# A change to a kernel

A Trainium2 kernel in raw Bass. Each change is traced through the code before it is run; then its result is given, and at the end why.

## The inputs

From the reference program:

~~~python
D_MODEL = 1024
BATCH = 1
SEQ = 512
DEPTH = 1
HEAD_DIM = 64
ATTN_SCALE = HEAD_DIM ** -0.5
SWA_Q_HEADS = 8
SWA_KV_HEADS = 2
SWA_GROUP = SWA_Q_HEADS // SWA_KV_HEADS
SWA_WINDOW = 128
SWA_BLOCK = 128
MOBA_HEADS = 8
MOBA_BLOCK = 256
MOBA_TOPK = 3
MOBA_Q_CHUNK = 32
NUM_BUCKETS = 32
MAX_EXACT = NUM_BUCKETS // 2
MAX_DISTANCE = 2048
N_ATTN_HEADS = SWA_Q_HEADS + MOBA_HEADS
SWA_Q_W = SWA_Q_HEADS * HEAD_DIM
SWA_KV_W = SWA_KV_HEADS * HEAD_DIM
MOBA_W = MOBA_HEADS * HEAD_DIM
N_BRANCHES = 2
IN_WIDTHS = (SWA_Q_W, SWA_KV_W, SWA_KV_W, MOBA_W, MOBA_W, MOBA_W, D_MODEL, D_MODEL)
IN_TOTAL = SWA_Q_W + 2 * SWA_KV_W + 3 * MOBA_W + N_BRANCHES * D_MODEL
D_FF = 4 * D_MODEL
N_MOD = 6
RMS_EPS = 1e-6
DEPTH_2 = 2
CHUNK = 64
N_A = DEPTH_2 // 2
N_B = DEPTH_2 - N_A
CONV_WIDTH = 3
N_HEADS = 16
HEAD_DIM_2 = D_MODEL // N_HEADS
D_FF_2 = -(-8 * D_MODEL // (3 * 256)) * 256
Q_BLOCK = 128
LN_EPS = 1e-5
DEEPNORM_ALPHA = (2.0 * DEPTH_2) ** 0.25
def setup_inputs(seed=0):
    out = dict(first_inputs(seed))
    for name, value in second_inputs(seed + 1).items():
        if name != "x":
            out[name + "_2"] = value
    return out
def setup_inputs(seed=0):
    import zlib
    import numpy as np
    out = dict(_drawn_inputs(seed))
    spreads = {}
    factors = {'norm1_g': 8.0,
     'norm2_g': 3.367,
     'attn_sinks': 64.0,
     'final_g': 2.922,
     'b_ada_2': 4.093,
     'w_ada_kv_2': 2.913,
     'b_ada_kv_2': 8.0,
     'w_k_2': 5.517,
     'w_f_2': 8.0,
     'b_f_2': 8.0,
     'attn_w_q_2': 5.52}
    for name, (base, spread) in spreads.items():
        noise = np.random.default_rng([zlib.crc32(name.encode()), seed]).standard_normal(out[name].shape)
        drawn = base * np.exp(spread * noise) if base else spread * noise
        out[name] = __import__('jax').numpy.asarray(drawn.astype(out[name].dtype))
    for name, factor in factors.items():
        out[name] = (out[name] * factor).astype(out[name].dtype)
    return out
~~~

## The kernel

This version passes the check below. Parts that the changes do not touch are left out, as marked.

~~~python
import math
from contextlib import ExitStack
import numpy as np
import concourse.bass as bass
from concourse import mybir
F = mybir.dt.float32
R = mybir.dt.float32r
ALU = mybir.AluOpType
ACT = mybir.ActivationFunctionType
P = 128
T = 512
D = 1024
KT = D // P
# ... lines 14 to 18 left out
QSCALE = 0.125
NW = 2
NRAW = 2
FF1 = 4096
# ... lines 23 to 33 left out
SKEW = P * 648
# ... lines 35 to 48 left out
    for col, dist, ok in [(m, 511 - m, 511 - m >= 0) for m in range(640)] + \
# ... lines 50 to 52 left out
class Bind:
    def matmul(self, *a, **k):
        return lambda e: e.matmul(*a, **k)
    def transpose(self, *a, **k):
        return lambda e: e.transpose(*a, **k)
    def activation(self, *a, **k):
        return lambda e: e.activation(*a, **k)
# ... lines 60 to 75 left out
    def dma(self, sem, *a, **k):
        return lambda e: e.dma_start(*a, **k).then_inc(sem, 16)
BIND = Bind()
class Engine:
    def __init__(self, sem, serial=False):
        self.sem, self.count, self.ops, self.seen, self.serial = sem, 0, [], {}, serial
    def put(self, waits, fn, inc=True):
        need = {}
        stack = [waits, self.last() if self.serial and self.count else None]
        while stack:
            w = stack.pop()
            if isinstance(w, list):
                stack.extend(w)
            elif w is not None:
                sem, value = w
                if value > self.seen.get(id(sem), 0):
                    self.seen[id(sem)] = value
                    need[id(sem)] = sem
        self.ops.append(([(s, self.seen[k]) for k, s in need.items()], fn(BIND), inc))
        if inc:
            self.count += 1
        return (self.sem, self.count)
    def last(self):
        return (self.sem, self.count)
    def replay(self, eng):
        for waits, fn, inc in self.ops:
            for sem, value in waits:
                eng.wait_ge(sem, value)
            ins = fn(eng)
            if inc:
                ins.then_inc(self.sem, 1)
class Buf:
    def __init__(self, ap, rel=None):
        self.ap, self.rel = ap, list(rel or [])
class Ring:
    def __init__(self, bufs):
        self.bufs, self.n = bufs, 0
    def next(self):
        self.n += 1
        return self.bufs[(self.n - 1) % len(self.bufs)]
class DmaSem:
    def __init__(self, sem):
        self.sem, self.count = sem, 0
def build(nc, a, out_t, scratch):
    ctx = ExitStack()
    with ctx:
        names = [0]
        def sb(stack, shape, dt):
            names[0] += 1
            return stack.enter_context(nc.sbuf_tensor(f"t{names[0]}", [P] + shape, dt))
        def semaphore(name):
            return ctx.enter_context(nc.semaphore(name))
        pe, act, dve, pool, sp = (Engine(semaphore(f"s_{n}"), n == "pool") for n in ("pe", "act", "dve", "pool", "sp"))
        ndma = [0]
        def dsem():
            ndma[0] += 1
            return DmaSem(semaphore(f"d{ndma[0]}"))
        stores = []
        def dma(ds, waits, dst, src):
            ds.count += 16
            s = ds.sem
            sp.put(waits, lambda e: e.dma(s, dst, src), inc=False)
            return (s, ds.count)
        def pool_dma(ds, waits, dst, src):
            ds.count += 16
            s = ds.sem
            pool.put(waits, lambda e: e.dma(s, dst, src), inc=False)
            return (s, ds.count)
        def barrier():
            return [e.last() for e in (pe, act, dve, pool)] + list(stores)
        psum = [Buf(ctx.enter_context(nc.psum_tensor(f"ps{i}", [P, T], F))) for i in range(8)]
        x_t = sb(ctx, [KT, T], F)
        raw = sb(ctx, [NRAW, 2048], F)
        WH = sb(ctx, [NW, 2048], R)
        WL = sb(ctx, [NW, 2048], R)
        H_t = sb(ctx, [2, KT, T], R)
        csb = sb(ctx, [D], F)
        vec = sb(ctx, [NV], F)
        mods = sb(ctx, [160], F)
        cst = sb(ctx, [NC], F)
# ... lines 156 to 161 stand in the diff
        hmask = cst[:, C_HEAD:C_HEAD + 16]
        zcol, rmse, lne = cols[:, 0:1], cols[:, 1:2], cols[:, 2:3]
        X = [Buf(x_t[:, k, :]) for k in range(KT)]
        xt = [[] for _ in range(KT)]
        d_c, d_v, d_x, d_cs, d_s = (dsem() for _ in range(5))
        t_cb = dma(d_cs, [], csb[:, :], a["c_b"])
        t_cst = pool_dma(d_c, [], cst[:, :], a["consts"])
# ... lines 169 to 174 stand in the diff
            for hf in range(2):
                k0 = 4 * hf
                xload[hf] = dma(dx[hf], waits, x_t[:, k0:k0 + 4, :],
                                a["x_t"][k0 * P:(k0 + 4) * P, :].rearrange("(kt p) n -> p kt n", p=P))
                for k in range(k0, k0 + 4):
                    xt[k] = [xload[hf]]
# ... lines 181 to 183 left out
        def plan_A(w, r0, c0, n):
            plan.extend(("A", w, r0 + 512 * s, c0) for s in range(n))
        def plan_B(w, c0):
            plan.append(("B", w, 0, c0))
# ... lines 188 to 195 left out
        for hf in range(2):
# ... lines 197 to 201 left out
        for hf in range(2):
# ... lines 203 to 207 left out
        def plan_ffn2(l):
            for f in range(5):
                if f == 4:
                    plan_B(f"gate{l}", 2560)
                    plan_B(f"up{l}", 2560)
                    plan.append(("C", f"down{l}", 2560, 0))
                plan_A(f"gate{l}", 0, 512 * f, 2)
                plan_A(f"up{l}", 0, 512 * f, 2)
                for hf in range(2):
                    plan_A(f"down{l}", 512 * f, 512 * hf, 1)
        for hf in range(2):
            for c0 in (1024, 2048, 0):
                plan_A("conv_w_in_2", 0, c0 + 512 * hf, 2)
        for hf in range(2):
            plan_A("conv_w_out_2", 0, 512 * hf, 2)
        plan_ffn2(0)
        for hf in range(2):
            plan_A("attn_w_q_2", 0, 512 * hf, 2)
# ... lines 226 to 233 stand in the diff
                self.ap, self.rel, self.sem, self.busy = ap, list(rel), dsem(), False
            def take(self):
                assert not self.busy
                self.busy = True
                return self
# ... lines 239 to 241 left out
        ada_sems = [DmaSem(semaphore(f"ada{i}")) for i in range(6)]
        ada_raws = []
        w_rel = [[] for _ in range(NW)]
        w_dma, w_conv = {}, {}
        state = {"dma": 0, "conv": 0, "take": 0}
        SHAPE = {"A": (4, 512), "B": (8, 256), "C": (2, 1024)}
        def slot_dma():
# ... lines 249 to 252 left out
            kt, nn = SHAPE[kind]
            r = raws[n % NRAW].take()
            src = a[w][r0:r0 + kt * P, c0:c0 + nn].rearrange("(kt p) n -> p kt n", p=P)
            dst = r.ap.rearrange("p (kt n) -> p kt n", kt=kt)
            w_dma[n] = (r, dma(r.sem, r.rel, dst, src))
            state["dma"] += 1
        pieces = []
        def conv_start(parts):
# ... lines 261 to 267 left out
            def piece(c):
                def go():
                    hi = act.put([landed, w_rel[b]], lambda e: e.activation(WH[:, b, c], r.ap[:, c], ACT.Copy))
                    lo = (pool if parts > 1 else dve).put([landed, hi, w_rel[b]], lambda e: e.tensor_tensor(
# ... lines 272 to 303 left out
        ada_rate, ada_credit = [1], [0]
        class Slot:
            pass
        def take(kind, w, r0, c0):
            n = state["take"]
            assert plan[n] == (kind, w, r0, c0), (plan[n], kind, w, r0, c0)
            ready_for(n)
            ahead(n + 1)
            ada_credit[0] += ada_rate[0]
            ada_step(int(ada_credit[0]))
            ada_credit[0] %= 1
            ada_load()
            state["take"] += 1
            s = Slot()
            kt, nn = SHAPE[kind]
            b = n % NW
            s.hi = WH[:, b, :].rearrange("p (kt n) -> p kt n", kt=kt)
            s.lo = WL[:, b, :].rearrange("p (kt n) -> p kt n", kt=kt)
            s.ready = w_conv.pop(n)
            s.b = b
            return s
        def release(s, ticket):
            w_rel[s.b] = [ticket]
        ada = []
        ada_pending = []
        cs_ready = [None]
        cs_last = [None]
        mod_raw = {}
        def ada_jobs(name, row0, nrows, col0, which):
# ... lines 333 to 350 stand in the diff
            ada_raws[:] = []
        def ada_load():
            while ada and not ada_hold[0]:
                free = [r for r in ada_raws if not r.busy]
                if not free:
                    return
                if ada[0][3] != cs_now[0]:
                    if ada_pending:
                        return
                    silu_c(dma(d_cs, [cs_last[0]], csb[:, :], a["c_b2"]))
                    cs_now[0] = ada[0][3]
# ... lines 362 to 368 stand in the diff
                r, landed, col = ada_pending.pop(0)
                t = None
                for i in range(2):
                    v = r.ap[:, i * D:(i + 1) * D]
                    t = dve.put([landed, cs_ready[0]], lambda e: e.tensor_tensor_reduce(
                        out=v, in0=v, in1=csb[:, :], scale=1.0, scalar=0.0, op0=ALU.mult, op1=ALU.add,
                        accum_out=mods[:, col + i:col + i + 1]))
                r.done([t])
                cs_last[0] = t
                mod_raw[col] = t
        def ada_until(col_end, col0):
            need = range(col0, col_end, 2)
            while not all(c in mod_raw for c in need):
                assert ada_pending or not ada_hold[0]
# ... lines 383 to 389 left out
        def mcol(v, k):
            return mods[:, v * 8 + k:v * 8 + k + 1]
        def vcol(name, k):
            return vec[:, VCOL[name] + k:VCOL[name] + k + 1]
        def mm3(bank, w_hi, w_lo, h_hi, h_lo, first, last, waits, inc):
            pe.put(waits, lambda e: e.matmul(bank, w_hi, h_hi, start=first, stop=False), inc=False)
            pe.put([], lambda e: e.matmul(bank, w_hi, h_lo, start=False, stop=False), inc=False)
            return pe.put([], lambda e: e.matmul(bank, w_lo, h_hi, start=False, stop=last), inc=inc)
        def gemm_A(w, r0, c0, nslots, rhs, bset, evac, last="i", mid=None):
            banks = [psum[4 * bset + i] for i in range(4)]
            done = [None] * 4
            def tile(sl, i, kt, first, final, waits):
                hi, lo, tk = rhs(kt)
                c = slice(i * P, (i + 1) * P)
                return mm3(banks[i].ap[:, :], sl.hi[:, kt % 4, c], sl.lo[:, kt % 4, c], hi, lo, first, final,
                           [sl.ready, tk, waits], final or (kt % 4 == 3 and i == 3))
            for s in range(nslots):
                sl = take("A", w, r0 + 512 * s, c0)
                final = s == nslots - 1
                ks = range(4 * s, 4 * s + 4)
                if final and last == "i":
                    for i in range(4):
                        for kt in ks:
                            done[i] = tile(sl, i, kt, kt == 0, kt == ks[3], banks[i].rel if kt == 0 else None)
                        if i == 3:
                            release(sl, done[3])
                        if i == 1 and mid:
                            mid()
                        evac(i, banks[i], done[i])
                else:
                    for kt in ks:
                        for i in range(4):
                            done[i] = tile(sl, i, kt, kt == 0, final and kt == ks[3], banks[i].rel if kt == 0 else None)
                    release(sl, done[3])
                    if final:
                        for i in range(4):
                            evac(i, banks[i], done[i])
        def gemm_B(w, c0, rhs, ring, evac):
            sl = take("B", w, 0, c0)
            for i in range(2):
                bank = ring.next()
                for kt in range(8):
                    hi, lo, tk = rhs(kt)
                    c = slice(i * P, (i + 1) * P)
                    t = mm3(bank.ap[:, :], sl.hi[:, kt, c], sl.lo[:, kt, c], hi, lo, kt == 0, kt == 7,
                            [sl.ready, tk, bank.rel if kt == 0 else None], kt == 7)
                    yield
                if i == 1:
                    release(sl, t)
                evac(i, bank, t)
        def gemm_V(w, c0, lhs, ring, evac):
            sl = take("B", w, 0, c0)
            for pair in range(2):
                bank = ring.next()
                for hf in range(2):
                    tok = slice((2 * pair + hf) * P, (2 * pair + hf + 1) * P)
                    o = bank.ap[:, 256 * hf:256 * hf + 256]
                    for kt in range(8):
                        hi, lo, tk = lhs(kt)
# ... lines 449 to 455 left out
        def run(gen):
            for _ in gen or ():
                pass
        def chain(*gens):
            for g in gens:
                yield from g
        def split(src, hi_ap, lo_ap, waits, hi_waits):
            hi = act.put([waits, hi_waits], lambda e: e.activation(hi_ap, src, ACT.Copy))
            lo = dve.put([waits, hi, hi_waits], lambda e: e.tensor_tensor(lo_ap, src, hi_ap.bitcast(F), ALU.subtract))
            return [hi, lo]
        col4 = cols[:, 56:64]
        col_rel = []
        class Norm:
            def __init__(self, stack, rel, layer, adder=dve):
                self.adder = adder
                self.ahead = adder is dve
                m = [Buf(sb(stack, [T], F)[:, :], rel) for _ in range(6)] if stack is not None else rel
                self.acc, self.rs, self.sq = m[0], m[1], Ring(m[2:4])
                self.tm = Ring(m[4:6])
                self.layer = layer
# ... lines 476 to 486 stand in the diff
            def add(self, k):
                if k or not self.layer:
                    self.sums(k)
            def sums(self, k):
                if self.layer:
                    if self.td is None:
                        self.td = pool.put([xt[k], self.dsum.rel], lambda e: e.tensor_copy(self.dsum.ap, X[k].ap))
                    else:
                        self.td = pool.put([xt[k], self.td], lambda e: e.tensor_tensor(
                            self.dsum.ap, self.dsum.ap, X[k].ap, ALU.add))
                if self.t is None:
                    self.t = act.put([xt[k], self.acc.rel], lambda e: e.activation(self.acc.ap, X[k].ap, ACT.Square))
                    return
                b = self.sq.next()
# ... lines 501 to 553 left out
        def modulated(nm, k, src, waits, A, B, cw, dst, rel):
# ... lines 555 to 557 left out
            hi = act.put([t, rel], lambda e: e.activation(dst[0][:, k, :], b.ap, ACT.Copy))
            def rest(tick):
                lo = dve.put([hi, rel], lambda e: e.tensor_tensor(
# ... lines 561 to 575 left out
        def rms_h(nm, w, A, B, t_rs=None):
# ... lines 577 to 588 left out
        def renorm(nm, eps, hs, xA, xB, xw, x_eng=None):
# ... lines 590 to 620 left out
        def residual(k, bank, tk, gate, w, nm=None):
            xt[k] = [dve.put([tk, xt[k], w], lambda e: e.scalar_tensor_tensor(
                out=X[k].ap, in0=bank.ap[:, :], scalar=gate, in1=X[k].ap, op0=ALU.mult, op1=ALU.add))]
            bank.rel = xt[k]
            if nm is not None:
                nm.add(k)
# ... lines 627 to 629 left out
        G_ring = Ring([psum[6], psum[7]])
# ... lines 631 to 633 left out
        def scores(h, ab):
            off = OFF[h.kind]
            st = ab.stats.next()
            sp_ = ab.sp.next()
# ... lines 638 to 641 left out
            for i in range(4):
                k0 = 0 if h.kind == "causal" else max(0, i - 1) * P
                n = (i + 1) * P - k0
                N = max(256, n)
# ... lines 646 to 651 stand in the diff
                         (h.q[0][:, tok], h.k[1][:, kr])]
                if h.extra:
                    pairs.append((h.extra[0][:, tok], h.extra[1][:, kr]))
                    w.append(h.extra[2])
# ... lines 656 to 661 left out
                t = dve.put([tk, h.bias_ready, sp_.rel, st.rel], lambda e: e.tensor_tensor_reduce(
                    out=piece, in0=bank.ap[:, 0:n], in1=bias, scale=1.0, scalar=LOW, op0=ALU.add, op1=ALU.max,
# ... lines 664 to 694 left out
        def weighted(h, ab, steps):
# ... lines 696 to 707 left out
            for step in steps:
                if step[0] == "t":
# ... lines 710 to 713 left out
                    for j in g:
                        for i in blocks[j]:
                            col = off[i] + (j * P if h.kind == "causal" else (j - max(0, i - 1)) * P)
                            tk = pe.put([h.norm[i], tb.rel if pos == 0 else None], lambda e, pos=pos, col=col: e.transpose(
                                tb.ap[:, pos:pos + P], sp_.ap[:, col:col + P], ident), inc=True)
                            pos += P
                    b0 = base[g[0]]
                    hi_ap, lo_ap = ab.pt[0][:, b0:b0 + pos], ab.pt[1][:, b0:b0 + pos]
                    tb.rel = split(tb.ap[:, 0:pos], hi_ap, lo_ap, [tk], ab.pt_rel[int(step[1])])
                    h.pt_ready[int(step[1])] = tb.rel
                    if g is groups[-1]:
                        sp_.rel = [tk]
                else:
                    j = int(step[1])
                    if j == 0:
                        h.bank = O_ring.next()
                    bank = h.bank
                    n = len(blocks[j]) * P
# ... lines 732 to 737 stand in the diff
                    pe.put([], lambda e, o=o, vh=vh, pl=pl: e.matmul(
                        o, vh, pl, start=False, stop=False, skip_group_check=True), inc=False)
                    tk = pe.put([], lambda e, o=o, vl=vl, ph=ph, j=j: e.matmul(
                        o, vl, ph, start=False, stop=j == 3, skip_group_check=True))
                    ab.pt_rel[need[j]] = [tk]
                    if j == 3:
                        r = slice(h.r0, h.r0 + 64)
                        h.out_ready = split(bank.ap[r, :], h.o[0][r, :], h.o[1][r, :], [tk], [h.s_done])
                        bank.rel = h.out_ready
# ... lines 747 to 752 left out
        def attend(heads, ab, gemm, quota):
            def fill(n):
                for _ in range(n):
                    next(gemm, None)
                    some_conv()
            def score_stream():
                for h in heads:
                    yield from scores(h, ab)
            stream = score_stream()
            count = [0, 0]
            def start(n):
                while count[0] < min(n, len(heads)):
                    heads[count[0]].start()
                    count[0] += 1
            def tiles(n):
                while count[1] < min(n, 4 * len(heads)):
                    next(stream)
                    count[1] += 1
                    start(count[1] // 4 + 2)
            gentle[0] = True
            start(2)
            for n in range(8):
                tiles(n + 1)
                fill(1)
            normalise(heads[0], ab)
            fill(1)
            for step in ("t0", "t1"):
                weighted(heads[0], ab, [step])
                fill(1)
# ... lines 782 to 788 stand in the diff
                    if step[0] != "+":
                        weighted(h, ab, [step])
                    elif nxt:
# ... lines 792 to 798 stand in the diff
            pass
        ada_jobs("ada_t", 0, 2048, 0, 0)
        ph = ExitStack()
        ada_memory(ph, 3, [])
        nm = Norm(ph, [], False, pool)
# ... lines 804 to 806 left out
        tb33 = sb(ph, [16], F)
        hot = sb(ph, [1024], F)
        rrow = sb(ph, [1024], F)
        d_t, d_r = dsem(), dsem()
        t_tab = pool_dma(d_t, [], tb33[0:32, :], a["rel_bias"])
# ... lines 812 to 833 left out
        for h0, c0, n in ((0, 640, 384), (8, 0, 640)):
            src = rrow[h0:h0 + 8, c0:c0 + n].unsqueeze(1).broadcast_to([8, P, n])
# ... lines 836 to 848 left out
        KV = [Buf(sb(ph, [6144], R), rel1) for _ in range(2)]
# ... lines 850 to 854 left out
        def zero_halves(b, rel):
            tks = []
            kv = k_view(b)
            for s in range(2):
                for odd in range(2):
                    r = slice(0, 64) if odd else slice(64, 128)
                    v = kv[r, s, odd::2, :].bitcast(F)
                    tks.append(pool.put(rel, lambda e, v=v: e.memset(v, 0.0)))
            return tks
        def attn_bufs(rel, pt):
            ab = AttnBufs()
# ... lines 866 to 872 left out
        ab = attn_bufs(rel1, pt_t)
        d_b = [dsem(), dsem()]
        nbias = [0]
        zeroed = [zero_halves(KV[i], rel1) for i in range(2)]
        def evac_q(dst, ready, t0, rel):
            def f(i, bank, tk):
                hi_ap, lo_ap = dst[:, 0, t0 + i, :], dst[:, 1, t0 + i, :]
                hi = act.put([tk, rel], lambda e: e.activation(hi_ap, bank.ap[:, :], ACT.Copy, scale=QSCALE))
                lo = dve.put([hi], lambda e: e.scalar_tensor_tensor(
# ... lines 882 to 894 left out
        def evac_v(b, ready):
            def f(pair, bank, tk):
                vv = v_view(b)
                src = bank.ap[:, :].rearrange("p (t n) -> p t n", t=2)
# ... lines 899 to 920 left out
        def bias_loader(h, table, n):
            def start():
# ... lines 923 to 926 left out
                src = bass.AP(tensor=skew.tensor, offset=table * SKEW + P - 1, ap=[[pitch, P], [1, n]])
# ... lines 928 to 939 left out
        def evac_kva(i, bank, tk):
# ... lines 941 to 950 left out
            src = tb.ap[:, :].rearrange("p (t n) -> p t n", t=4)
# ... lines 952 to 955 left out
        for n in range(8):
            t_, g = n % 4, n // 4
            h = Head()
            h.kind, h.extra, h.pt_ready, h.after = "swa", None, {}, lambda: None
            hd = t_ + 4 * g
# ... lines 961 to 978 left out
        def kv_gemm(g, wk, ck, wv, cv, rhs, buf):
            return chain(gemm_B(wk, ck, rhs, G_ring, evac_k(buf, kb_ready[g % 2])),
                         gemm_V(wv, cv, rhs, G_ring, evac_v(buf, vb_ready[g % 2])))
# ... lines 982 to 994 left out
        def evac_gate(i0):
            def f(i, bank, tk):
                b = sg_r.next()
                t = act.put([tk, b.rel], lambda e: e.activation(b.ap, bank.ap[:, :], ACT.Copy))
                bank.rel = [t]
                first_gate[i0 + i] = (b, t)
            return f
        moba = []
        for g in range(2):
            kv = KV[(g + 1) % 2]
            def make(h, n, g=g):
                h.start = bias_loader(h, 8 + 4 * g + n, 512)
            moba += group_heads(kv, zeroed[(g + 1) % 2], Qb, qb_ready, kb_ready[(g + 1) % 2],
                                vb_ready[(g + 1) % 2], 2 * g, make)
        free_kv(KV[1], moba[3])
        attend(wrap(swa + moba), ab, chain(
            gemm_B("w_in", 768, rhs_H, G_ring, evac_q(Qb, qb_ready, 0, rel1)),
            gemm_B("w_in", 1024, rhs_H, G_ring, evac_q(Qb, qb_ready, 2, rel1)),
# ... lines 1013 to 1019 stand in the diff
        ph.close()
        ph = ExitStack()
# ... lines 1022 to 1027 stand in the diff
        ada_jobs("ada2_0", 0, 6144, 48, 1)
        ada_jobs("adakv_t", 0, 2048, 144, 1)
        ada_jobs("ada2_1", 0, 6144, 96, 1)
        load_x(rel2)
        MGt = [None] * KT
        def rhs_of(t, ready):
            return lambda k: (t[:, 0, k, :], t[:, 1, k, :], ready[k])
        for hf in range(2):
            sgs, ms = [None] * 4, [None] * 4
            def evac_sig(i, bank, tk):
                b = sg_r.next()
# ... lines 1039 to 1048 left out
            def evac_yb(i, bank, tk):
# ... lines 1050 to 1058 left out
                MGt[k] = split(m.ap, MG[:, 0, k, :], MG[:, 1, k, :], [t], rel2)
                m.rel = MGt[k]
            if hf:
                gemm_A("w_in", 0, 2304 + 512 * hf, 2, rhs_H, 0, evac_sig)
# ... lines 1063 to 1065 left out
            gemm_A("w_branch_a", 0, 512 * hf, 1, rhs_of(Qa, oa_ready), 1, evac_ya)
            gemm_A("w_in", 0, 3328 + 512 * hf, 2, rhs_H, 0, evac_sig)
            gemm_A("w_branch_b", 0, 512 * hf, 1, rhs_of(Qb, ob_ready), 1, evac_yb)
        Hrel[0] = [pe.last()]
# ... lines 1070 to 1077 stand in the diff
                4 * hf + i, bank, tk, mcol(2, 4 * hf + i), t_g1, nm), "k" if hf == 0 else "i")
        rms_h(nm, [w2], cA, cB)
        ada_end()
        rel3 = barrier()
        ph.close()
        outer.close()
# ... lines 1084 to 1090 stand in the diff
        def mlp_in(f):
            act_t = AC[f % 2]
            ready = [None] * 4
            def evac(i, bank, tk):
                b = f_r.next()
                t = act.put([tk, b.rel], lambda e: e.activation(b.ap, bank.ap[:, :], ACT.Relu))
                bank.rel = [t]
                t = pool.put([t], lambda e: e.tensor_tensor(b.ap, b.ap, b.ap, ALU.mult))
                ready[i] = split(b.ap, act_t[:, 0, i, :], act_t[:, 1, i, :], [t], ac_rel[f % 2])
                b.rel = ready[i]
            gemm_A("w_mlp_in", 0, 512 * f, 2, rhs_H, 0, evac)
            return rhs_of(act_t, ready)
        def mods2(l, part, n):
            return mod_bias(48 + 48 * l + part, n, VCOL["b_ada_2"] + 48 * l + part)
        V0 = 6
        for f in range(FF1 // 512):
            r = mlp_in(f)
# ... lines 1108 to 1115 stand in the diff
                wz = dve.put([], lambda e: e.memset(cD, 0.0))
            for hf in range(2):
                gemm_A("w_mlp_out", 512 * f, 512 * hf, 1, r, hf if end else 1 - hf, lambda i, bank, tk, hf=hf: residual(
                    4 * hf + i, bank, tk, mcol(5, 4 * hf + i), t_mod, nm if end else None), "i" if hf else "k")
            ac_rel[f % 2] = [pe.last()]
        Hrel[0] = [pe.last()]
# ... lines 1122 to 1127 left out
        nm = Norm(ph, rel4, True)
        ada_rate[0] = 1.6
# ... lines 1130 to 1136 left out
        for hf in range(2):
# ... lines 1138 to 1157 left out
            def evac_gb(i, bank, tk):
                k = 4 * hf + i
                c, t = cs[i]
                t = dve.put([tk, t], lambda e: e.tensor_tensor(c.ap, bank.ap[:, :], c.ap, ALU.mult))
                bank.rel = [t]
                YCt[k] = split(c.ap, YC[:, 0, k, :], YC[:, 1, k, :], [t], rel4)
# ... lines 1164 to 1176 stand in the diff
                4 * hf + i, bank, tk, mcol(V0 + 2, 4 * hf + i), t_m2, nm), mid=None if hf else nm.shift)
        def ln1_h(nm, w):
            renorm(nm, lne, [(cA, cB, w[0], HH, Ht, Hrel[0])], cC, cD, w[1])
        ln1_h(nm, w_ln1)
        ada_end()
        rel5 = barrier()
# ... lines 1183 to 1185 left out
        def ffn2(l, t_m, before, nm, AC, rel, rings, n):
            V = 6 + 6 * l
            g_r = Ring([Buf(sb(rings, [T], F)[:, :], rel) for _ in range(4)])
            f_r = Ring([Buf(sb(rings, [T], F)[:, :], rel) for _ in range(n)] or nm.sq.bufs)
            ac_rel = [rel, rel]
            def evacs(f):
                act_t = AC[f % 2]
                ready = [None] * 4
# ... lines 1194 to 1210 left out
            def narrow(f):
# ... lines 1212 to 1214 left out
                sl = take("C", f"down{l}", 2560, 0)
                order = [4, 5, 6, 7, 0, 1, 2, 3]
                tks = [None] * 8
                for kt in range(2):
                    hi, lo, tk = r(kt)
# ... lines 1220 to 1240 left out
            Hrel[0] = [pe.last()]
        ph = ExitStack()
        Q2 = sb(ph, [2, KT, T], R)
        inner = ExitStack()
        KVt = sb(inner, [12288], R)
        top = ExitStack()
        nm = Norm(top, rel5, True)
        AC = [KVt[:, 4096 * i:4096 * (i + 1)].rearrange("p (s k n) -> p s k n", s=2, k=4) for i in range(2)]
        V1 = 12
        g2, b2 = vec8("ln2_g_2"), vec8("ln2_b_2")
        w_fox = []
        def fox_cols():
            t_kv = mod_bias(144, 16, VCOL["b_ada_kv_2"])
# ... lines 1254 to 1259 stand in the diff
        hq = (hq[:, 0, :, :], hq[:, 1, :, :])
        hqt = [None] * KT
        rel6 = [pe.last()]
        renorm(nm, lne, [(cA, cB, w_fox[0], hq, hqt, rel6), (cC, cD, w_fox[1], HH, Ht, Hrel[0])], cE, cF, w_fox[2])
        d_sx = dsem()
        t_spill = dma(d_sx, [xt[k] for k in range(KT)], scratch["x"][:, :].rearrange("(kt p) n -> p kt n", p=P), x_t[:, :, :])
        stores.append(t_spill)
        q_ready = [None] * KT
        xf = x_t[:, :, :].rearrange("p k n -> p (k n)")
        relx = [t_spill]
        AF = xf[:, 2560:3072]
        z1, z2, z3 = (xf[0:16, 512 * i:512 * (i + 1)] for i in range(3))
# ... lines 1272 to 1284 stand in the diff
                hi, lo, tk = rhs_H(k)
                t = mm3(bank.ap[0:16, :], wfh[:, 16 * k:16 * k + 16], wfl[:, 16 * k:16 * k + 16], hi, lo, k == 0, k == 7,
                        [tw, tk, bank.rel], True)
# ... lines 1288 to 1291 left out
            t = act.put([t], lambda e: e.activation(e1, e1, ACT.Exp, scale=-1.0))
# ... lines 1293 to 1311 left out
        for hf in range(2):
            gemm_A("attn_w_q_2", 0, 512 * hf, 2, lambda k: (hq[0][:, k, :], hq[1][:, k, :], hqt[k]), hf,
                   evac_q(Q2, q_ready, 4 * hf, rel6),
                   mid=forget if hf else None)
# ... lines 1316 to 1319 left out
        KV = [Buf(KVt[:, 6144 * i:6144 * (i + 1)], q_done) for i in range(2)]
        AFr = Ring([Buf(sb(inner, [T], R), rel7) for _ in range(2)])
        BF = sb(inner, [T], R)
        kb_ready = [{k: None for k in range(4)} for _ in range(2)]
        vb_ready = [{k: None for k in range(2)} for _ in range(2)]
        run(gemm_B("w_k_2", 0, rhs_H, G_ring, evac_k(KV[0], kb_ready[0])))
        forget_sums()
        KV[1].rel = [q_done, fgate["hi"], fgate["lo"]]
        tz = pool.put([relx], lambda e: e.memset(AF, 0.0))
        tzb = pool.put([rel7], lambda e: e.memset(BF[:, :].bitcast(F), 0.0))
        ft = []
        for r in (64, 96):
            ft.append(pool.put([tz], lambda e, r=r: e.memset(AF[r:r + 16, :], 1.0)))
        for r in (0, 32):
            ft.append(pool.put([tzb], lambda e, r=r: e.memset(BF[r:r + 16, :].bitcast(F), 1.0)))
        ft.append(act.put([tz, fgate["hi"]], lambda e: e.activation(AF[0:16, :], fF, ACT.Copy)))
# ... lines 1336 to 1342 stand in the diff
        fox = []
        for g in range(4):
            kv = KV[g % 2]
            def make(h, n, g=g):
                hd = 4 * g + n
                def start():
                    if hd >= 2:
                        fox[hd - 2].af.rel = [fox[hd - 2].s_done]
                    b = AFr.next()
                    t = pool.put([ft, b.rel], lambda e: e.tensor_scalar(
                        b.ap[:, :], AF, hmask[:, hd:hd + 1], 1.0, ALU.mult, ALU.mult))
                    h.extra = (b.ap[:, :], BF[:, :], [t, ft])
# ... lines 1355 to 1365 stand in the diff
        t = dma(d_rx, rel9, x_t[:, :, :], scratch["x"][:, :].rearrange("(kt p) n -> p kt n", p=P))
        for k in range(KT):
            xt[k] = [t]
# ... lines 1369 to 1378 stand in the diff
        ph.close()
        ph = ExitStack()
        nm = Norm(ph, rel10, True)
        AC = [sb(ph, [2, 4, T], R) for _ in range(2)]
# ... lines 1383 to 1391 stand in the diff
        block = ctx.enter_context(nc.Block())
        @block.sync
        def _(eng):
            sp.replay(eng)
            last = {}
            for sem, value in finals:
                last[id(sem)] = (sem, max(value, last.get(id(sem), (sem, 0))[1]))
            for sem, value in last.values():
                eng.wait_ge(sem, value)
        @block.tensor
        def _(eng):
            pe.replay(eng)
        @block.scalar
        def _(eng):
            act.replay(eng)
        @block.vector
        def _(eng):
            dve.replay(eng)
        @block.gpsimd
        def _(eng):
            pool.replay(eng)
def kernel(**inputs):
# ... lines 1414 to 1432 left out
    w_in = g["w_in"][0]
# ... lines 1434 to 1448 left out
    out_t = nc.dram_tensor("out_t", (D, T), F, kind="ExternalOutput").ap()
    scratch = {"skew": nc.dram_tensor("skew", (16, SKEW), F, kind="Internal").ap(),
               "x": nc.dram_tensor("x_keep", (D, T), F, kind="Internal").ap()}
# ... lines 1452 to 1454 left out
~~~

## The check

Each version is built for the chip and then run in the instruction-level simulator with its race detector on. The run must end, and the outputs must be finite and agree with the reference within bounds. A version can fail by a data race, a semaphore race, a deadlock, NaN or inf, wrong values, a read of memory that it has not written, or a refusal by the build. The simulator fills memory that was never written with NaN and refuses most reads of bytes that still belong to an earlier tile. The race detector takes semaphore waits and drains, with what follows from them, as order. Queue order serves between TensorE's matmuls and transposes, except in the row-tile case below; on another engine it does not order a compute instruction's write after an earlier compute instruction's read, whatever the distance. It also counts as data races, when nothing orders them, two engines on one PSUM bank and 32-partition quadrant, reads included; two matmuls from different row tiles of one tiling mode into one bank and quadrant; and two Pool instructions in which different Q7 cores both read or both write the same 16 partitions, the cores being counted from each operand's start partition. A wait on an engine's compute instruction covers its earlier compute instructions. Most reads of SBUF or PSUM bytes last written under another tensor's name are refused, padding included.

## Change 1, to the kernel above

~~~diff
--- before.py
+++ after.py
@@ -156,6 +156,7 @@
         cols = sb(ctx, [64], F)
         stat = sb(ctx, [2, 5, 4], F)
         small = sb(ctx, [32], F)
+        wfr = sb(ctx, [P], F)
         ident = cst[:, C_ID:C_ID + P]
         ones = cst[:, C_ONE:C_ONE + P]
         maskT = cst[:, C_MASK:C_MASK + T]
@@ -169,6 +170,7 @@
         t_vec = pool_dma(d_v, [], vec[:, :], a["vecs"])
         t_sink = pool_dma(d_s, [], small[:, 0:8], a["sinks"])
         t_sink = pool_dma(d_s, [], small[0:16, 8:9], a["b_f"])
+        t_wf = pool_dma(dsem(), [], wfr[:, :].rearrange("p (k n) -> p k n", k=8), a["w_f_2"].rearrange("(k p) n -> p k n", p=P))
         xload = [None, None]
         dx = [dsem(), dsem()]
         def load_x(waits):
@@ -226,8 +228,8 @@
         for g in range(4):
             plan_B("w_k_2", 256 * g)
             plan_B("w_v_2", 256 * g)
-        for hf in range(2):
-            plan_A("attn_w_o_2", 0, 512 * hf, 2)
+        for g in range(4):
+            plan_B("attn_w_o_2", 256 * g)
         plan_ffn2(1)
         class Raw:
             def __init__(self, ap, rel):
@@ -333,18 +335,19 @@
             for r in range(0, nrows, 256):
                 ada.append((name, row0 + r, col0 + r // P, which))
         def silu_c(landed):
-            r = ada_raws[0].take()
+            r = ada_raws[-1].take()
             t = act.put([landed, r.rel], lambda e: e.activation(r.ap[:, 0:D], csb[:, :], ACT.Sigmoid))
             t = dve.put([t], lambda e: e.tensor_tensor(csb[:, :], csb[:, :], r.ap[:, 0:D], ALU.mult))
             r.done([t])
             cs_ready[0] = t
         cs_now = [0]
         ada_hold = [False]
+        ada_queue = [dma]
         def ada_memory(stack, n, rel):
             assert not ada_pending
             ada_hold[0] = False
             ada_raws[:] = [Raw(sb(stack, [2048], F)[:, :], rel) for _ in range(n)]
-            for r, sem in zip(ada_raws, ada_sems):
+            for r, sem in zip(ada_raws, ada_sems[:3] if ada_queue[0] is dma else ada_sems[3:]):
                 r.sem = sem
         def ada_end():
             ada_step()
@@ -362,7 +365,7 @@
                 name, row, col, _ = ada.pop(0)
                 r = free[0].take()
                 src = a[name][row:row + 256, :].rearrange("(a p) k -> p a k", p=P)
-                ada_pending.append((r, dma(r.sem, r.rel, r.ap.rearrange("p (a k) -> p a k", a=2), src), col))
+                ada_pending.append((r, ada_queue[0](r.sem, r.rel, r.ap.rearrange("p (a k) -> p a k", a=2), src), col))
         def ada_step(most=100):
             while ada_pending and most:
                 most -= 1
@@ -476,11 +479,12 @@
                 if layer:
                     self.s, self.dsum = m[4], m[5]
                 self.t = self.td = self.late = None
+            spare = 7
             def shift(self):
-                t = pe.put([xt[0], psum[7].rel, t_cst], lambda e: e.matmul(
-                    psum[7].ap[:, :], ones, X[0].ap, start=True, stop=True))
-                t = act.put([t, self.s.rel], lambda e: e.activation(self.s.ap, psum[7].ap[:, :], ACT.Copy, scale=8.0))
-                psum[7].rel = [t]
+                t = pe.put([xt[0], psum[self.spare].rel, t_cst], lambda e: e.matmul(
+                    psum[self.spare].ap[:, :], ones, X[0].ap, start=True, stop=True))
+                t = act.put([t, self.s.rel], lambda e: e.activation(self.s.ap, psum[self.spare].ap[:, :], ACT.Copy, scale=8.0))
+                psum[self.spare].rel = [t]
                 for k in range(KT):
                     xt[k] = [dve.put([t, xt[k]], lambda e: e.tensor_tensor(X[k].ap, X[k].ap, self.s.ap, ALU.subtract))]
                 self.sums(0)
@@ -646,6 +650,7 @@
                 bank = S_ring.next()
                 o = bank.ap[:, 0:N]
                 tok = slice(i * P, (i + 1) * P)
+                assert None not in h.k_ready()
                 w = [h.q_ready(), h.k_ready(), bank.rel]
                 kr = slice(k0, k0 + N)
                 pairs = [(h.q[0][:, tok], h.k[0][:, kr]), (h.q[1][:, tok], h.k[0][:, kr]),
@@ -732,6 +737,7 @@
                     o = bank.ap[:, j * P:j * P + n]
                     ph, pl = ab.pt[0][:, base[j]:base[j] + n], ab.pt[1][:, base[j]:base[j] + n]
                     vh, vl = h.v[0](j), h.v[1](j)
+                    assert None not in h.v_ready()
                     firstw = [bank.rel if j == 0 else None, h.v_ready(), h.pt_ready[need[j]]]
                     pe.put(firstw, lambda e, o=o, vh=vh, ph=ph, j=j: e.matmul(
                         o, vh, ph, start=j == 0, stop=False, skip_group_check=True), inc=False)
@@ -782,7 +788,7 @@
             for n, h in enumerate(heads):
                 nxt = heads[n + 1] if n + 1 < len(heads) else None
                 seq = SEQ[h.kind]
-                extra = max(0, quota - len(seq))
+                extra = max(0, quota[n] - len(seq))
                 for at, step in enumerate(seq):
                     if at == NORM[h.kind] and nxt:
                         normalise(nxt, ab)
@@ -792,7 +798,7 @@
                         weighted(nxt, ab, [step[1:]])
                     lead = LEAD[h.kind][at]
                     tiles(4 * n + (lead if nxt and nxt.kind == h.kind else min(lead, 12)))
-                    fill(2 if at < extra else (1 if at < quota else 0))
+                    fill(2 if at < extra else (1 if at < quota[n] else 0))
             run(gemm)
             gentle[0] = False
         class AttnBufs:
@@ -1013,7 +1019,7 @@
             kv_gemm(1, "w_in", 1280, "w_in", 1792, rhs_H, KV[1]),
             kv_gemm(0, "w_in", 1536, "w_in", 2048, rhs_H, KV[0]),
             gemm_B("w_in", 2304, rhs_H, G_ring, evac_gate(0)),
-            gemm_B("w_in", 2560, rhs_H, G_ring, evac_gate(2))), 8)
+            gemm_B("w_in", 2560, rhs_H, G_ring, evac_gate(2))), [8] * 16)
         oa_ready = [[swa[t_].out_ready, swa[t_ + 4].out_ready] for t_ in range(4)]
         ob_ready = [[moba[2 * t_].out_ready, moba[2 * t_ + 1].out_ready] for t_ in range(4)]
         rel2 = barrier()
@@ -1022,6 +1028,7 @@
         MG = sb(ph, [2, KT, T], R)
         m_r = Ring([Buf(sb(ph, [T], F)[:, :], rel2) for _ in range(4)])
         y_r = Ring([Buf(sb(ph, [T], F)[:, :], rel2) for _ in range(2)])
+        ada_queue[0] = pool_dma
         ada_memory(ph, 2, rel2)
         ada_rate[0] = 1.25
         ada_jobs("ada_t", 2048, 4096, 16, 0)
@@ -1070,8 +1077,8 @@
         t_g1 = mod_bias(16, 8, VCOL["ada_b"] + 16)
         nm = Norm(None, sg_r.bufs + y_r.bufs, False)
         for hf in range(2):
+            ada_hold[0] = True
             if hf:
-                ada_hold[0] = True
                 t_mod = mod_bias(24, 16, VCOL["ada_b"] + 24)
                 w2 = fold(cA, cB, t_mod, 3, 4, vec8("norm2_g"), None)
             gemm_A("w_out", 0, 512 * hf, 2, rhs_of(MG, MGt), hf, lambda i, bank, tk, hf=hf: residual(
@@ -1084,7 +1091,7 @@
         ph = ExitStack()
         ada_memory(ph, 3, rel3)
         nm = Norm(ph, rel3, False)
-        ada_rate[0] = 1.4
+        ada_rate[0] = 1.6
         AC = [sb(ph, [2, 4, T], R) for _ in range(2)]
         f_r = Ring([Buf(sb(ph, [T], F)[:, :], rel3) for _ in range(4)])
         ac_rel = [rel3, rel3]
@@ -1108,8 +1115,9 @@
             end = f == FF1 // 512 - 1
             if f == 0:
                 t_mod = mod_bias(40, 8, VCOL["ada_b"] + 40)
+            if f == FF1 // 512 - 2:
+                ada_hold[0] = True
             if end:
-                ada_hold[0] = True
                 t_m2 = mods2(0, 0, 48)
                 wx = scaled(cC, vec8("final_g"), ALPHA)
                 w2 = fold(cE, cF, t_m2, V0, V0 + 1, vec8("final_g"), None)
@@ -1164,13 +1172,13 @@
                 c.rel = YCt[k]
             gemm_A("conv_w_in_2", 0, 1024 + 512 * hf, 2, rhs_H, hf, evac_gc)
             gemm_A("conv_w_in_2", 0, 2048 + 512 * hf, 2, rhs_H, 1 - hf, evac_v2)
+            ada_hold[0] = hf == 1
             gemm_A("conv_w_in_2", 0, 512 * hf, 2, rhs_H, hf, evac_gb)
         Hrel[0] = [pe.last()]
         def ln1_cols(l, t_m):
             V = 6 + 6 * l
             return [fold(cA, cB, t_m, V + 3, V + 4, vec8("ln1_g_2", l), vec8("ln1_b_2", l)),
                     [scaled(cC, vec8("ln1_g_2", l), ALPHA), scaled(cD, vec8("ln1_b_2", l), ALPHA)]]
-        ada_hold[0] = True
         w_ln1 = ln1_cols(0, t_m2)
         for hf in range(2):
             gemm_A("conv_w_out_2", 0, 512 * hf, 2, rhs_of(YC, YCt), hf, lambda i, bank, tk, hf=hf: residual(
@@ -1254,6 +1262,8 @@
             t_m3 = mods2(1, 0, 48)
             w_fox.extend([fold(cA, cB, t_m3, V1, V1 + 1, g2, b2), fold(cC, cD, t_kv, 18, 19, g2, b2),
                           [scaled(cE, g2, ALPHA), scaled(cF, b2, ALPHA)], t_m3])
+        wfh, wfl = KVt[:, 8192:8320], KVt[:, 8320:8448]
+        tw = split(wfr[:, :], wfh, wfl, [t_wf], rel5)
         ffn2(0, t_m2, fox_cols, nm, AC, rel5, top, 0)
         t_m3 = w_fox[3]
         hq = KVt[:, 0:8192].rearrange("p (s k n) -> p s k n", s=2, k=KT)
@@ -1272,13 +1282,8 @@
         fr = xf[0:16, 3072:3584]
         e1 = xf[0:16, 3584:4096]
         fF = xf[0:16, 1536:2048]
-        g = nm.tm.bufs[0]
-        wfr = g.ap[:, 0:P]
-        wfh, wfl, fhi = KVt[:, 8192:8320], KVt[:, 8320:8448], KVt[:, 8448:8960]
-        d_wf = dsem()
-        t_wf = dma(d_wf, [dve.last(), act.last()], wfr.rearrange("p (k n) -> p k n", k=8), a["w_f_2"].rearrange("(k p) n -> p k n", p=P))
+        fhi = KVt[:, 8448:8960]
         fgate = {}
-        tw = split(wfr, wfh, wfl, [t_wf, rel6], rel6)
         def forget():
             bank = psum[0]
             for k in range(KT):
@@ -1336,7 +1341,7 @@
         ft.append(act.put([tz, fgate["lo"]], lambda e: e.activation(AF[32:48, :], z3, ACT.Copy)))
         ft.append(act.put([tzb, fgate["hi"]], lambda e: e.activation(BF[64:80, :], fF, ACT.Copy, scale=-1.0)))
         ft.append(act.put([tzb, fgate["lo"]], lambda e: e.activation(BF[96:112, :], z3, ACT.Copy, scale=-1.0)))
-        zeroed = [zero_halves(KV[i], KV[i].rel) for i in range(2)]
+        zeroed = [zero_halves(KV[0], KV[0].rel), []]
         rel8 = [rel7, t_spill, ft, fgate["lo"]]
         ab = attn_bufs(rel8, pt_t)
         run(gemm_V("w_v_2", 0, rhs_H, G_ring, evac_v(KV[0], vb_ready[0])))
@@ -1355,11 +1360,36 @@
                     h.bias_ready = None
                     h.bias = lambda q: maskT[:, 128 * (3 - q):512]
                     h.af = b
+                    if hd == 1:
+                        zeroed[1].extend(zero_halves(KV[1], KV[1].rel))
                 h.start = start
             fox += group_heads(kv, zeroed[g % 2], Q2, q_ready, kb_ready[g % 2], vb_ready[g % 2], 2 * g, make)
             free_kv(kv, fox[-1])
-        attend(fox, ab, chain(*(kv_gemm(g, "w_k_2", 256 * g, "w_v_2", 256 * g, rhs_H, KV[g % 2]) for g in (1, 2, 3))), 8)
-        o_ready = [[fox[2 * t_].out_ready, fox[2 * t_ + 1].out_ready] for t_ in range(KT)]
+        o_ready = [None] * KT
+        def w_o(g, kts, sl, banks, evac=None, mid=None):
+            for i in range(2):
+                c = slice(i * P, (i + 1) * P)
+                for kt in kts:
+                    tk = mm3(banks[i].ap[:, :], sl.hi[:, kt, c], sl.lo[:, kt, c], Q2[:, 0, kt, :], Q2[:, 1, kt, :],
+                             kt == 0, kt == 7, [sl.ready, o_ready[kt], banks[i].rel if kt == 0 else None], kt == kts[-1])
+                    yield
+                if i == 1 and kts[-1] == 7:
+                    release(sl, tk)
+                if i == 1 and mid:
+                    mid()
+                if evac:
+                    evac(2 * g + i, banks[i], tk)
+        first_o = {}
+        def early_o():
+            yield
+            for t_ in range(6):
+                o_ready[t_] = [fox[2 * t_].out_ready, fox[2 * t_ + 1].out_ready]
+            first_o["sl"] = take("B", "attn_w_o_2", 0, 0)
+            yield from w_o(0, range(6), first_o["sl"], psum[6:8])
+        attend(fox, ab, chain(*(kv_gemm(g, "w_k_2", 256 * g, "w_v_2", 256 * g, rhs_H, KV[g % 2]) for g in (1, 2, 3)),
+                              early_o()), [8] * 2 + [7] * 10 + [3] * 4)
+        for t_ in (6, 7):
+            o_ready[t_] = [fox[2 * t_].out_ready, fox[2 * t_ + 1].out_ready]
         Hrel[0] = [pe.last()]
         rel9 = barrier()
         d_rx = dsem()
@@ -1369,10 +1399,14 @@
         inner.close()
         top = ExitStack()
         nm = Norm(top, rel9, True)
+        nm.spare = 3
         w_ln1 = ln1_cols(1, t_m3)
-        for hf in range(2):
-            gemm_A("attn_w_o_2", 0, 512 * hf, 2, rhs_of(Q2, o_ready), hf, lambda i, bank, tk, hf=hf: residual(
-                4 * hf + i, bank, tk, mcol(V1 + 2, 4 * hf + i), t_m3, nm), mid=None if hf else nm.shift)
+        def o_res(k, bank, tk):
+            residual(k, bank, tk, mcol(V1 + 2, k), t_m3, nm)
+        run(w_o(0, (6, 7), first_o["sl"], psum[6:8], o_res, nm.shift))
+        for g, banks in ((1, (0, 1)), (2, (2, 4)), (3, (6, 0))):
+            sl = take("B", "attn_w_o_2", 0, 256 * g)
+            run(w_o(g, range(8), sl, [psum[b] for b in banks], o_res))
         ln1_h(nm, w_ln1)
         rel10 = barrier()
         top.close()
@@ -1383,9 +1417,9 @@
         ffn2(1, t_m3, nothing, nm, AC, rel10, ph, 4)
         renorm(nm, lne, [], vec8("ln2_g_2", 1), vec8("ln2_b_2", 1), t_vec, ACT)
         d_o = dsem()
-        for hf in range(2):
-            t_out = dma(d_o, [xt[k] for k in range(4 * hf, 4 * hf + 4)],
-                        out_t[512 * hf:512 * hf + 512, :].rearrange("(kt p) n -> p kt n", p=P), x_t[:, 4 * hf:4 * hf + 4, :])
+        for k in range(0, KT, 2):
+            t_out = dma(d_o, [xt[k], xt[k + 1]], out_t[k * P:(k + 2) * P, :].rearrange("(kt p) n -> p kt n", p=P),
+                        x_t[:, k:k + 2, :])
         ph.close()
         assert state["take"] == len(plan) and not ada and not ada_pending
         finals = [t_out] + stores
~~~

### Trace

1. The hunks in order:
   - `wfr`: a new 128-column fp32 tile, filled by a Pool DMA on its own semaphore.
   - Plan: `attn_w_o_2` becomes four B slots.
   - `silu_c` takes `ada_raws[-1]`. `ada_queue` picks SP or Pool, and the sems split as `[:3]` and `[3:]`.
   - `spare` names the shift bank (7, or 3 in the last norm).
   - Two asserts on `k_ready` and `v_ready`.
   - `quota` becomes a list per head.
   - `ada_queue[0] = pool_dma` from the merge phase on. Holds start earlier in w_out, mlp and conv; the mlp rate is 1.6.
   - `wfh`/`wfl` are split before `ffn2(0)`; the old load through `nm.tm.bufs[0]` goes.
   - KV[1] is zeroed inside head 1's start.
   - `w_o`/`early_o` use banks 6,7 early, then (0,1), (2,4), (6,0).
   - The output leaves in four DMAs.

2. `wfr`. The Pool DMA writes all 8×16 columns under that name. `split(wfr[:, :], wfh, wfl, [t_wf], rel5)` makes both readers wait on `t_wf`. The targets are KVt columns 8192 to 8448, while AC and `hq` cover 0 to 8192, so `ffn2` leaves them alone. `fhi` starts at 8448. The growth is 512 bytes per partition. The sum cannot be formed because NV and NC are left out. The visible tiles in the `ffn2(0)` phase come to 100 KiB fixed plus 32+48+12+8, about 200 KiB, under the roughly 208 KiB that the Trainium skill's SBUF page leaves usable, with only small tiles to add.

3. Removed `wfr` block. The waits on `dve.last()` and `act.last()` guarded the reuse of a norm buffer, and that buffer is no longer written there. The `rel6` wait guarded KVt writes. The targets are now first written after `rel5`, the barrier at which KVt is opened. Nothing is lost.

4. Ada on the Pool queue. Can a semaphore be raised by two queues? Phase 1 uses ada0 to ada2 on SP; later phases use ada3 to ada5 on Pool. Each raw has one DMA in flight: it waits on `r.rel`, the DVE reduce that itself waited for `landed`. New raws wait on a barrier holding `dve.last()`, after `ada_end` drained the pending ones. Every ticket is recorded before its waiter, so no cycle of waits forms. In `ada_load`, `silu_c` runs only with `ada_pending` empty, so `ada_raws[-1]` is not busy.

5. Earlier hold in w_out. `ada_until` asserts `ada_pending or not ada_hold[0]`. The merge phase has 4 takes at hf 0 and 6 at hf 1. At rate 1.25 and 2 raws, take 1 loads 2. Credits reach 12.5 by take 10, and the first step finds nothing, so 11 are stepped and 13 loaded. `mod_bias(24, 16)` needs columns 24 to 38; with the earlier jobs from column 16 on, that is 12 jobs. 13 suffice.

6. Earlier hold in mlp. Remaining jobs: 3+24+8+24 = 59. Credit enters at 0.5. Takes 1 and 2 load three jobs, then the conditioning vector switches once `mod_bias(40, 8)` empties the pending list. Takes before the hold at f = 6: 24+2 = 26. Takes 3 to 26 step floor(0.7+38.4) = 39. That gives 45 loads if `ada_until` reloads (its body is left out), else 43. `mods2(0, 0, 48)` needs 27. Left: 14 or 16.

7. Conv. Credit enters at 0.7. Loading takes: 6 at hf 0 and 4 at hf 1 before `ada_hold[0] = hf == 1` acts. Take 1 steps none and loads m raws (m left out); takes 2 to 10 step floor(0.3+14.4) = 14. Loads are 16 with m = 2 and 17 with m = 3. Even the tighter pair, 16 needed against 16, leaves no job for `assert ... not ada`.

8. Fill count in `attend(fox, ...)`. Before the loop: 8+1+2 = 11. Quotas give 16+70+12 = 98, total 109. `gemm_B` yields 16. If `gemm_V` yields 16 (its yield line is left out), three groups give 96, plus 1 and 12 for `early_o`, exactly 109. Heads 0 and 1 end at fill 27, head 3 at 41, head 7 at 69, head 11 at 97.

9. K/V readiness. The V evacuations land at calls 33, 65 and 97. Heads 4, 8 and 12 begin weighting after fills 41, 69 and 97, so V is set, for group 3 by its very last call. K is complete at calls 17, 49 and 81. Tiles of head 12 with a lead up to 12 come in head 10, after fill 83. LEAD is left out; a lead of 13 in head 9 would be met from its sixth step. Buffer reuse: group 2's first K evacuation is call 41, now later in head 3 than with quota 8. Group 3's is call 73, after head 7 ends at 69.

10. `early_o`. Call 97 ends at its bare `yield`; call 98 falls in head 12 and reads `out_ready` of heads 0 to 11, all set before call 98. Banks 6 and 7 wait on `banks[i].rel` at kt 0, which the last V evacuation is expected to set. `kt == kts[-1]` increments at kt 5. The slot is not released, since 5 is not 7. Could a conversion overwrite it? `ahead(n + 1)` fills only the other buffer, and take n+1 comes after `release(sl, tk)`.

11. Completion of W_o. kt 6 and 7 continue with start False on banks 6 and 7. The shift matmul now uses bank 3, so its start flag cannot clear those bits: the PSUM page of the Trainium skill says such a clear covers the whole bank. The mid call follows residual 0 and precedes residual 1, the old order. Later pairs wait on bank rel: bank 6 on residual 0, bank 0 on residual 2. k = 2g+i matches columns 256g+128i.

12. KV[1] zeroing. `zeroed[1]` is empty when `group_heads` receives it. If that code copied the list, would head 4 miss the memsets? Its scores wait on `h.extra[2]`, a later Pool ticket on the serial Pool engine, issued after head 1's start. That covers the memsets. KV[1].rel is still the `q_done`/`fgate` list when head 1 starts, before any group 1 evacuation.

13. Output. Four DMAs add 64 to `d_o`; only the total is waited on, and each pair waits on both its `xt`. All 1024 rows are covered.

14. The riskiest new access is the early W_o read of Q2 for heads 0 to 11. It is closed by the `o_ready` tickets taken at call 98, one call after head 11 ends. The tight counts (16 ada jobs, V at call 97) come out exactly even, which points to tuned values. The remaining doubt lies in left-out leads, yields and SBUF sizes. The forecast is that the version passes.

Verdict before the run: it passes the check (chance of passing: 82 in 100).

### Result

The version passed the check.

## Why change 1 passed

A near version failed with a data race:

~~~text
RaceCondition: Single-core race (core 0)
WRITE(t1) without proper synchronization with prior op READ(t1) which is Pool instruction #307, but this WRITE is only synchronized with Pool instructions through #306.
Prior Instruction I-16772 :  PL TensorCopy wait:S[s_pe]>=968 out=[dt.float32@t100_set:[[512, 128], [1, 512]]] in=[dt.float32@t1_set+512:[[4096, 128], [1, 512]]]  update:S[s_pool]++1
Current Instruction I-15469 : DVE TensorTensor wait:S[s_dve]>=1354 out=[dt.float32@t1_set+512:[[4096, 128], [1, 512]]] in=[dt.float32@t1_set+512:[[4096, 128], [1, 512]], dt.float32@t99_set:[[512, 128], [1, 512]]] op=AluOpType.subtract  update:S[s_dve]++1
~~~

From that version to this one:

~~~diff
--- before.py
+++ after.py
@@ -480,9 +480,10 @@
                     self.s, self.dsum = m[4], m[5]
                 self.t = self.td = self.late = None
+            spare = 7
             def shift(self):
-                t = pe.put([xt[0], psum[7].rel, t_cst], lambda e: e.matmul(
-                    psum[7].ap[:, :], ones, X[0].ap, start=True, stop=True))
-                t = act.put([t, self.s.rel], lambda e: e.activation(self.s.ap, psum[7].ap[:, :], ACT.Copy, scale=8.0))
-                psum[7].rel = [t]
+                t = pe.put([xt[0], psum[self.spare].rel, t_cst], lambda e: e.matmul(
+                    psum[self.spare].ap[:, :], ones, X[0].ap, start=True, stop=True))
+                t = act.put([t, self.s.rel], lambda e: e.activation(self.s.ap, psum[self.spare].ap[:, :], ACT.Copy, scale=8.0))
+                psum[self.spare].rel = [t]
                 for k in range(KT):
                     xt[k] = [dve.put([t, xt[k]], lambda e: e.tensor_tensor(X[k].ap, X[k].ap, self.s.ap, ALU.subtract))]
@@ -1366,5 +1367,5 @@
             free_kv(kv, fox[-1])
         o_ready = [None] * KT
-        def w_o(g, kts, sl, banks, evac=None):
+        def w_o(g, kts, sl, banks, evac=None, mid=None):
             for i in range(2):
                 c = slice(i * P, (i + 1) * P)
@@ -1375,4 +1376,6 @@
                 if i == 1 and kts[-1] == 7:
                     release(sl, tk)
+                if i == 1 and mid:
+                    mid()
                 if evac:
                     evac(2 * g + i, banks[i], tk)
@@ -1397,16 +1400,12 @@
         top = ExitStack()
         nm = Norm(top, rel9, True)
+        nm.spare = 3
         w_ln1 = ln1_cols(1, t_m3)
         def o_res(k, bank, tk):
             residual(k, bank, tk, mcol(V1 + 2, k), t_m3, nm)
-        run(w_o(0, (6, 7), first_o["sl"], psum[6:8], o_res))
+        run(w_o(0, (6, 7), first_o["sl"], psum[6:8], o_res, nm.shift))
         for g, banks in ((1, (0, 1)), (2, (2, 4)), (3, (6, 0))):
             sl = take("B", "attn_w_o_2", 0, 256 * g)
-            gen = w_o(g, range(8), sl, [psum[b] for b in banks], o_res)
-            if g == 1:
-                for _ in range(4):
-                    next(gen)
-                nm.shift()
-            run(gen)
+            run(w_o(g, range(8), sl, [psum[b] for b in banks], o_res))
         ln1_h(nm, w_ln1)
         rel10 = barrier()
~~~

The easiest place to break is the order of `nm.shift` against the norm sums. `shift` rewrites every `X[k]` on the Vector engine, and its waits are only `[t, xt[k]]`. `t` is a Scalar ticket, so it covers earlier Scalar reads of `X[k]`, but no Pool ticket is among them. `residual` ends in `nm.add(k)`. In a layer norm, `add(0)` does nothing, because of `if k or not self.layer`. `add(1)` calls `sums(1)`, which reads `X[1]` on Pool: with a `tensor_copy` when no sum has started, as in the near version. So the shift is safe after residual 0 and unsafe after residual 1. In `w_o`, `if i == 1 and mid: mid()` stands before `evac`, which gives that order.

The near version evacuated both tiles of group 0, then called `nm.shift()` four yields into group 1. Its message names the Pool TensorCopy reading `t1_set+512`, which is `X[1]`, and the Vector subtract writing the same bytes, with Pool covered only through #306. The rule comes from the code's wait lists and the message. A wait alone would not mend it: the sum would still hold `X[1]` unshifted (not run).

The earlier call brings a second need. At that moment bank 7 holds the finished, unread tile 1, and `psum[7].rel` does not yet cover it. A shift matmul there would overwrite it (not run). `nm.spare = 3` moves it away.

On a chip. No chip run of this version is shown, and a pass in the simulator leaves that open.

The trace in hindsight. The forecast was right. Step 11 came nearest: it found that the mid call "follows residual 0 and precedes residual 1", and that the shift uses bank 3. It never named the Pool read in `sums(1)` that makes the order matter, and it spoke of cleared bits where bank 7 already held a finished tile. Step 14 ranked the early Q2 read as riskiest instead. One small false item: step 1's "bank 3 in the last norm"; a later `nm = Norm(ph, rel10, True)` keeps spare 7. The counts 13, 59, 45 or 43, 14 to 16 and 109 hold on recount. Steps 5 to 10 and the space total leaned on left-out bodies (`ada_until`, `gemm_V` yields, SEQ, LEAD, conv raws); the pass settles those doubts for the simulator.

To carry over. When a call that rewrites tiles in place is moved among evacuations, list every engine that has already read those tiles by then, and check that its waits cover those reads and that its scratch PSUM bank holds no unread result.
